# A change to a kernel

A Trainium2 kernel in Tile for eight cores. Each change is traced through the code before it is run; then its result is given, and at the end why.

## The inputs

From the reference program:

~~~python
D_MODEL = 1024
BATCH = 1
SEQ = 2048
DEPTH = 1
HEAD_DIM = 64
ATT_Q_HEADS = 6
ATT_KV_HEADS = 2
ATT_GROUP = ATT_Q_HEADS // ATT_KV_HEADS
RET_HEADS = 6
POOL_WIDTH = D_MODEL - (ATT_Q_HEADS + RET_HEADS) * HEAD_DIM
POOL_WINDOWS = (2, 4, 8, 16)
POOL_GROUPS = len(POOL_WINDOWS)
POOL_GROUP_WIDTH = POOL_WIDTH // POOL_GROUPS
WINDOW = 128
BLOCK = 128
RET_CHUNK = 128
N_BUCKETS = 32
MAX_DISTANCE = 128
D_FF = 4 * D_MODEL
RMS_EPS = 1e-6
ROPE_BASE = 10000.0
NEG_INF = -1e30
ATT_Q_W = ATT_Q_HEADS * HEAD_DIM
ATT_KV_W = ATT_KV_HEADS * HEAD_DIM
RET_W = RET_HEADS * HEAD_DIM
IN_SIZES = (ATT_Q_W, ATT_KV_W, ATT_KV_W, RET_W, RET_W, RET_W, RET_W, POOL_WIDTH)
IN_WIDTH = sum(IN_SIZES)
SPLIT_POINTS = tuple(int(v) for v in np.cumsum(IN_SIZES)[:-1])
MIX_WIDTH = ATT_Q_W + RET_W + POOL_WIDTH
kernel_name = "hybrid_swa_retention_pool_block"
_drawn_inputs = setup_float32
def setup_float32(seed: int = 0) -> dict:
    key = jax.random.key(0)
    ks = jax.random.split(key, 12)
    f32 = jnp.float32
    nrm = lambda k, s: jax.random.normal(k, s, dtype=f32)
    return {
        "x": nrm(ks[0], (BATCH, SEQ, D_MODEL)),
        "attn_norm_g": 1.0 + 0.1 * nrm(ks[1], (DEPTH, D_MODEL)),
        "w_in": nrm(ks[2], (DEPTH, D_MODEL, IN_WIDTH)) * D_MODEL ** -0.5,
        "attn_sinks": 0.5 * nrm(ks[3], (DEPTH, ATT_Q_HEADS)),
        "rel_bias": 0.5 * nrm(ks[4], (N_BUCKETS, ATT_Q_HEADS)),
        "pool_w": nrm(ks[5], (DEPTH, POOL_GROUPS, POOL_GROUP_WIDTH, POOL_GROUP_WIDTH)) * POOL_GROUP_WIDTH ** -0.5,
        "pool_scale": 1.0 + 0.1 * nrm(ks[6], (DEPTH, POOL_WIDTH)),
        "w_out": nrm(ks[7], (DEPTH, MIX_WIDTH, D_MODEL)) * MIX_WIDTH ** -0.5,
        "mlp_norm_g": 1.0 + 0.1 * nrm(ks[8], (DEPTH, D_MODEL)),
        "w_up": nrm(ks[9], (DEPTH, D_MODEL, D_FF)) * D_MODEL ** -0.5,
        "w_down": nrm(ks[10], (DEPTH, D_FF, D_MODEL)) * D_FF ** -0.5,
        "final_norm_g": 1.0 + 0.1 * nrm(ks[11], (D_MODEL,)),
    }
def setup_float32(seed=0):
    import zlib
    import numpy as np
    out = dict(_drawn_inputs(seed))
    spreads = {}
    factors = {'attn_sinks': 8.0}
    for name, (base, spread) in spreads.items():
        noise = np.random.default_rng([zlib.crc32(name.encode()), seed]).standard_normal(out[name].shape)
        drawn = base * np.exp(spread * noise) if base else spread * noise
        out[name] = __import__('jax').numpy.asarray(drawn.astype(out[name].dtype))
    for name, factor in factors.items():
        out[name] = (out[name] * factor).astype(out[name].dtype)
    return out
def setup_inputs():
    return {k: jnp.asarray(v).astype(jnp.bfloat16) for k, v in setup_float32(0).items()}
~~~

## The kernel

This version passes the check below.

~~~python
from contextlib import ExitStack
import ml_dtypes
import numpy as np
import concourse.bass as bass
from concourse.kernels.custom_comms.operand import DstId, remote_transfer
from concourse.libnrt import TRN2_NUM_CORES_PER_NODE, PhysicalAddress, get_dma_mask_from_physical, logical_to_physical_core_id
from concourse import mybir
from concourse.masks import make_identity
F32 = mybir.dt.float32
BF = mybir.dt.bfloat16
AF = mybir.ActivationFunctionType
ALU = mybir.AluOpType
AX = mybir.AxisListType
ET = mybir.EngineType
EPS = 1e-6
NEG = -8e30
GROUPS = [list(range(8))]
def _gather_routes(slot):
    phys = [logical_to_physical_core_id(lg, slot, trn_type="TRN2") for lg in range(TRN2_NUM_CORES_PER_NODE)]
    routes = {}
    for lg, ph in enumerate(phys):
        dst = phys[lg - lg % 8]
        routes[ph] = (lg % 8, dst, get_dma_mask_from_physical(ph, dst))
    total = {}
    for _, dst, mask in routes.values():
        total[dst] = total.get(dst, 0) + bin(mask).count("1")
    return {ph: r + (total[r[1]],) for ph, r in routes.items()}
def input_shard_spec():
    return {}
def _bf(a):
    return np.ascontiguousarray(np.asarray(a, np.float32).astype(ml_dtypes.bfloat16))
def _gammas():
    return 1.0 - 2.0 ** (-5.0 - np.arange(6, dtype=np.float64))
def _rot_table():
    inv = (1.0 / (np.float32(10000.0) ** np.linspace(0.0, 1.0, 32, dtype=np.float32))).astype(np.float32)
    ang = (np.arange(2048, dtype=np.float32)[:, None] * inv[None, :]).astype(np.float32).astype(np.float64)
    t = (np.arange(2048) % 256).astype(np.float64)[:, None] + 1.0
    g = _gammas()[None, :]
    dec = np.stack([0.125 * g ** (-t), g ** t], axis=1)
    trig = np.stack([np.cos(ang), np.sin(ang)], axis=1)
    tab = dec[:, :, None, :, None] * trig[:, None, :, None, :]
    return _bf(tab.reshape(2048, 768))
def _mask_table():
    j = np.arange(128)[:, None]
    i = np.arange(128)[None, :]
    return _bf(np.concatenate([(i >= j).astype(np.float32), np.eye(128)[::-1]], axis=1))
def _core_table():
    g = _gammas()
    tab = np.zeros((8, 128, 50), np.float64)
    for c in range(8):
        for p in range(3):
            for hh in range(2):
                d = g[2 * p + hh] ** (256.0 * (c - 4))
                tab[c, hh * 64:(hh + 1) * 64, p] = 1.0 / d
                tab[c, hh * 64:(hh + 1) * 64, 3 + p] = d
        tab[c, :, 6:6 + c] = 1.0
        for t, ws in enumerate(((2, 4), (8, 16))):
            for hh, w in enumerate(ws):
                n = np.arange(16) + 1.0
                cnt = np.minimum(n, w) if c == 0 else np.full(16, float(w))
                tab[c, hh * 64:(hh + 1) * 64, 14 + t * 16:30 + t * 16] = w / cnt
                tab[c, hh * 64:(hh + 1) * 64, 48 + t] = 1.0 / w
        tab[c, :, 46] = NEG if c == 0 else 0.0
        tab[c, :, 47] = 0.0 if c == 0 else 1.0
    return tab.reshape(1024, 50).astype(np.float32)
def _bucket_table():
    dist = 255 - np.arange(512)
    n = np.maximum(dist, 0)
    large = 16 + (np.log(np.maximum(n, 1) / 16) / np.log(128 / 16) * 16).astype(np.int64)
    b = np.where(n < 16, n, np.minimum(large, 31))
    tab = np.zeros((33, 512), np.float32)
    ok = (dist >= 0) & (dist < 128)
    tab[b[ok], np.arange(512)[ok]] = 8.0
    tab[32, ~ok] = NEG
    return _bf(tab)
def kernel(tc, ins, outs):
    nc = tc.nc
    v, s, g, pe, sy = nc.vector, nc.scalar, nc.gpsimd, nc.tensor, nc.sync
    x, out = ins["x"], outs[0]
    w_in, w_out, w_up, w_down = ins["w_in"], ins["w_out"], ins["w_up"], ins["w_down"]
    rot_d = nc.inline_tensor(_rot_table(), name="rot_tab")
    mask_d = nc.inline_tensor(_mask_table(), name="mask_tab")
    core_d = nc.inline_tensor(_core_table(), name="core_tab")
    buck_d = nc.inline_tensor(_bucket_table(), name="buck_tab")
    skew_d = nc.dram_tensor("skew", [6, 512], BF)
    with (
        tc.sbuf_pool(name="keep", bufs=1) as keep,
        tc.psum_pool(name="ps", bufs=8) as pp,
        tc.manual_schedule(engines={ET.PE, ET.DVE, ET.Activation, ET.Pool, ET.SP}),
    ):
        def bank(shape, dt=F32):
            return pp.tile(shape, dt, name="bk", tag="bk")
        x_sb = keep.tile([128, 2, 1024], BF, name="x_sb")
        yT = keep.tile([128, 8, 256], BF, name="yT")
        x1 = keep.tile([128, 2, 1024], F32, name="x1")
        def wchunk(k, n):
            return keep.tile([128, k, n], BF, name="wch", tag="wch", bufs=13, padded_shape=[128, 4096 // n, n] if 4096 % n == 0 else None)
        ident = keep.tile([128, 128], BF, name="ident")
        cols = keep.tile([128, 18], F32, name="cols")
        epsc = keep.tile([128, 1], F32, name="epsc")
        r2 = keep.tile([128, 2], F32, name="r2")
        with tc.sbuf_pool(name="early", bufs=1) as ep, tc.sbuf_pool(name="tmp", bufs=2) as tp:
            xp = ep.tile([128, 1024], BF, name="xp")
            xT = ep.tile([128, 8, 384], BF, name="xT")
            rows = ep.tile([18, 128], BF, name="rows")
            maskt = ep.tile([128, 256], BF, name="maskt")
            tri, flip = maskt[:, 0:128], maskt[:, 128:256]
            cot = ep.tile([128, 50], F32, name="cot")
            rot = ep.tile([128, 2, 2, 2, 192], BF, name="rot")
            brev = ep.tile([128, 2, 6, 256], BF, name="brev")
            sink = ep.tile([128, 6], BF, name="sink")
            nsink = ep.tile([128, 6], F32, name="nsink")
            pw = ep.tile([128, 2, 128], BF, name="pw")
            ones_b = ep.tile([128, 128], BF, name="ones_b")
            buck = ep.tile([33, 512], BF, name="buck")
            relb = ep.tile([33, 6], BF, name="relb")
            rvec = ep.tile([6, 512], BF, name="rvec")
            def load_in(eng, lo, hi, parts=1, between=()):
                tl = wchunk(8, hi - lo)
                kn = 8 // parts
                for c in range(parts):
                    if c:
                        between[c - 1]()
                    (eng if c == 0 else sy).dma_start(out=tl[:, c * kn:(c + 1) * kn, :], in_=w_in[0, c * kn * 128:(c + 1) * kn * 128, lo:hi].rearrange("(k p) n -> p k n", p=128))
                return tl
            def cols_of(tiles):
                def w(kt, a, b):
                    for lo, tl in tiles:
                        n = tl.shape[2]
                        if lo <= a and b <= lo + n:
                            return tl[:, kt, a - lo:b - lo]
                    raise AssertionError((a, b))
                return w
            zero = ep.tile([128, 512], BF, name="zero")
            v.memset(zero[:], 0.0)
            g.dma_start(out=relb[0:32, :], in_=ins["rel_bias"][:, :])
            g.memset(relb[32:33, :], 1.0)
            make_identity(nc, ident[:])
            regs = []
            def load_x():
                pid = sy.partition_id()
                tok0 = pid * 256
                tokp = (pid * 256 + 1920) % 2048
                regs.extend((pid, tok0, tokp))
                for b in range(2):
                    sy.dma_start(out=x_sb[:, b, :], in_=x[0, bass.ds(tok0 + b * 128, 128), :])
            def load_small():
                s.dma_start(out=buck[:], in_=buck_d[:, :])
                s.dma_start(out=rows[0:8, :], in_=ins["attn_norm_g"][0, :].rearrange("(k p) -> k p", p=128))
                s.preload_act_table_set("natural_log_exp_and_others")
                load_x()
            w0l = load_in(s, 0, 256, 2, (load_small,))
            pid, tok0, tokp = regs
            w0 = cols_of([(0, w0l), (256, load_in(sy, 256, 512))])
            v.memset(epsc[:], EPS)
            v.memset(ones_b[:], 1.0)
            sy.dma_start(out=xp[:], in_=x[0, bass.ds(tokp, 128), :])
            g.dma_start(out=maskt[:], in_=mask_d[:, :])
            g.dma_start(out=rows[8:16, :], in_=ins["mlp_norm_g"][0, :].rearrange("(k p) -> k p", p=128))
            g.dma_start(out=rows[16:18, :], in_=ins["pool_scale"][0, :].rearrange("(k p) -> k p", p=128))
            g.dma_start(out=sink[:], in_=ins["attn_sinks"][0, :].partition_broadcast(128))
            warm = bank([128, 512])
            def warm_up(n):
                for i in range(n):
                    pe.matmul(warm[:], lhsT=zero[:, 0:128], rhs=zero[:], start=True, stop=True)
            warm_up(6)
            pb = bank([6, 512])
            pe.matmul(pb[:], lhsT=relb[:], rhs=buck[:], start=True, stop=True)
            v.tensor_copy(out=rvec[:], in_=pb[:])
            sy.dma_start(out=cot[:], in_=core_d[bass.ds(pid * 128, 128), :])
            sy.dma_start(out=skew_d[:, :], in_=rvec[:])
            w2k = load_in(sy, 1024, 1408)
            sy.dma_start(out=brev[:, 1, :, :], in_=bass.AP(skew_d, 0, [[1, 128], [512, 6], [1, 256]]))
            sy.dma_start(out=rot[:].rearrange("p b k t n -> p b (k t n)"), in_=rot_d[bass.ds(tok0, 256), :].rearrange("(b p) n -> p b n", p=128))
            w2 = cols_of([(0, w2k), (384, load_in(sy, 1408, 1792))])
            w4 = cols_of([(0, load_in(sy, 2176, 2432))])
            w1 = cols_of([(0, load_in(sy, 512, 1024))])
            w3 = cols_of([(0, load_in(sy, 1792, 2176))])
            wot, wut, wdt = [], [], []
            def load_out(c):
                wot.append(wchunk(4, 1024))
                sy.dma_start(out=wot[c][:], in_=w_out[0, c * 512:(c + 1) * 512, :].rearrange("(k p) n -> p k n", p=128))
            def load_up(c):
                sy.dma_start(out=wut[c][:], in_=w_up[0, :, c * 512:(c + 1) * 512].rearrange("(k p) n -> p k n", p=128))
            def load_down(c):
                wdt.append(wchunk(4, 1024))
                sy.dma_start(out=wdt[c][:], in_=w_down[0, c * 512:(c + 1) * 512, :].rearrange("(k p) n -> p k n", p=128))
            load_out(0)
            pc = bank([128, 18], BF)
            pe.transpose(pc[:, 0:8], rows[0:8, :], ident[0:8, 0:8])
            v.tensor_copy(out=cols[:, 0:8], in_=pc[:, 0:8])
            def x_tile(b):
                return xp[:, :] if b == 0 else x_sb[:, b - 1, :]
            ssq = ep.tile([128, 3], F32, name="ssq")
            rinv = ep.tile([128, 3], F32, name="rinv")
            nrinv = ep.tile([128, 3], F32, name="nrinv")
            lnt = ep.tile([128, 3], F32, name="lnt")
            dg = ep.tile([128, 3, 2, 128], BF, name="dg")
            junk = tp.tile([128, 1024], BF, name="junk", tag="junk", bufs=1)
            junk1 = tp.tile([128, 1024], BF, name="junk1", tag="junk1", bufs=1)
            def row_scale(lo, hi):
                s.activation(out=lnt[:, lo:hi], in_=ssq[:, lo:hi], func=AF.Ln, scale=1.0 / 1024, bias=epsc[:])
                s.activation(out=rinv[:, lo:hi], in_=lnt[:, lo:hi], func=AF.Exp, scale=-0.5)
            def x_T(b, i):
                pt = bank([128, 4, 128], BF)
                for k in range(4):
                    pe.transpose(pt[:, k, :], x_tile(b)[:, (4 * i + k) * 128:(4 * i + k + 1) * 128], ident[:])
                return pt
            def x_T_out(b, i, pt, eng):
                if eng is v:
                    v.tensor_tensor(out=xT[:, 4 * i:4 * i + 4, b * 128:(b + 1) * 128], in0=pt[:],
                                    in1=cols[:, 4 * i:4 * i + 4].unsqueeze(2).to_broadcast([128, 4, 128]), op=ALU.mult)
                else:
                    for k in range(4):
                        kt = 4 * i + k
                        s.activation(out=xT[:, kt, b * 128:(b + 1) * 128], in_=pt[:, k, :], func=AF.Copy, scale=cols[:, kt:kt + 1])
            s.activation(out=junk[:], in_=x_tile(1), func=AF.Square, accum_out=ssq[:, 1:2])
            pts = {}
            for b in (1, 2):
                for i in range(2):
                    pts[b, i] = x_T(b, i)
            x_T_out(1, 0, pts[1, 0], v)
            x_T_out(1, 1, pts[1, 1], v)
            x_T_out(2, 0, pts[2, 0], s)
            x_T_out(2, 1, pts[2, 1], v)
            s.activation(out=junk[:], in_=x_tile(2), func=AF.Square, accum_out=ssq[:, 2:3])
            row_scale(1, 3)
            s.activation(out=junk[:], in_=x_tile(0), func=AF.Square, accum_out=ssq[:, 0:1])
            row_scale(0, 1)
            wdiag = ep.tile([128, 8, 128], BF, name="wdiag")
            g.memset(pw[:], 0.0)
            for t in range(2):
                for hh in range(2):
                    g.dma_start(out=pw[hh * 64:hh * 64 + 64, t, hh * 64:hh * 64 + 64], in_=ins["pool_w"][0, 2 * t + hh, :, :])
            g.tensor_tensor(out=wdiag[:], in0=ident[:].unsqueeze(1).to_broadcast([128, 8, 128]),
                            in1=cot[:, 6:14].unsqueeze(2).to_broadcast([128, 8, 128]), op=ALU.mult)
            pwA = ep.tile([128, 2, 128], BF, name="pwA")
            pwB = ep.tile([128, 2, 128], BF, name="pwB")
            rb = ep.tile([128, 384], F32, name="rb")
            kN = ep.tile([128, 384], BF, name="kN")
            kX = ep.tile([128, 384], BF, name="kX")
            qT = ep.tile([128, 3, 256], BF, name="qT")
            pq = [bank([128, 2, 256]), bank([128, 256])]
            def wmm(dst, w, lo, t0, t1=384):
                for kt in range(8):
                    pe.matmul(dst, lhsT=w(kt, lo, lo + 128), rhs=xT[:, kt, t0:t1], start=(kt == 0), stop=(kt == 7))
            prb = None
            def rb_diag(b):
                v.tensor_scalar(out=dg[:, b, 0, :], in0=ident[:], scalar1=rinv[:, b:b + 1], scalar2=None, op0=ALU.mult)
                v.scalar_tensor_tensor(out=dg[:, b, 1, :], in0=ident[:], scalar=rinv[:, b:b + 1], in1=dg[:, b, 0, :], op0=ALU.mult, op1=ALU.subtract)
            def rb_mm(b):
                for i in range(2):
                    pe.matmul(prb[:, b * 128:(b + 1) * 128], lhsT=ones_b[:], rhs=dg[:, b, i, :], start=(i == 0), stop=(i == 1))
            for b in (1, 2):
                rb_diag(b)
            for b in range(2):
                for j in range(2):
                    wmm(pq[0][:, j, b * 128:(b + 1) * 128], w0, j * 128, 128 + b * 128, 256 + b * 128)
            wmm(pq[1][:], w0, 256, 128)
            prb = bank([128, 384])
            for b in (1, 2):
                rb_mm(b)
            ppt = [x_T(0, i) for i in range(2)]
            s.copy(out=rb[:, 128:384], in_=prb[:, 128:384])
            x_T_out(0, 0, ppt[0], s)
            x_T_out(0, 1, ppt[1], v)
            v.tensor_tensor(out=qT[:, 0:2, :], in0=pq[0][:], in1=rb[:, 128:384].unsqueeze(1).to_broadcast([128, 2, 256]), op=ALU.mult)
            pka = bank([128, 384])
            wmm(pka[:, 128:384], w0, 384, 128)
            rb_diag(0)
            g.tensor_scalar(out=nrinv[:], in0=rinv[:], scalar1=-1.0, scalar2=None, op0=ALU.mult)
            v.tensor_tensor(out=kN[:, 128:384], in0=pka[:, 128:384], in1=rb[:, 128:384], op=ALU.mult)
            def tokmm(ps, b, w, lo, hi, kts=range(8)):
                for kt in kts:
                    pe.matmul(ps, lhsT=xT[:, kt, b * 128:(b + 1) * 128], rhs=w(kt, lo, hi), start=(kt == 0), stop=(kt == 7))
            pk = [None, None]
            pk[0] = bank([128, 384])
            tokmm(pk[0][:], 1, w2, 0, 384, range(4))
            wmm(pka[:, 0:128], w0, 384, 0, 128)
            rb_mm(0)
            s.copy(out=rb[:, 0:128], in_=prb[:, 0:128])
            v.tensor_tensor(out=qT[:, 2, :], in0=pq[1][:], in1=rb[:, 128:384], op=ALU.mult)
            v.tensor_tensor(out=kN[:, 0:128], in0=pka[:, 0:128], in1=rb[:, 0:128], op=ALU.mult)
            for kv in range(2):
                s.copy(out=kX[64 - kv * 64:128 - kv * 64, :], in_=kN[kv * 64:kv * 64 + 64, :])
            v.tensor_scalar(out=brev[:, 0, :, 0:128], in0=brev[:, 1, :, 0:128], scalar1=cot[:, 46:47], scalar2=None, op0=ALU.add)
            v.tensor_copy(out=brev[:, 0, :, 128:256], in_=brev[:, 1, :, 128:256])
            v.tensor_scalar(out=nsink[:], in0=sink[:], scalar1=-1.0, scalar2=None, op0=ALU.mult)
            units = [(hh, b, None) for b in (1, 0) for hh in range(2)] + [(hh, None, 2) for hh in range(2)]
            members = {u: ([(p, u[1]) for p in range(2)] if u[2] is None else [(2, b) for b in range(2)]) for u in units}
            sc = {}
            for i in range(0, 6, 2):
                for u in units[i:i + 2]:
                    hh, b, h2 = u
                    sc[u] = bank([128, 2, 256])
                    pe.matmul(sc[u][:], lhsT=flip, rhs=brev[:, b, hh:hh + 3:2, :] if h2 is None else brev[:, :, 4 + hh, :], start=True, stop=False)
                if i == 0:
                    tokmm(pk[0][:], 1, w2, 0, 384, range(4, 8))
                for m in range(2):
                    for u in units[i:i + 2]:
                        hh = u[0]
                        p, b = members[u][m]
                        lo = hh * 64
                        kk = kN if (2 * p + hh) // 3 == hh else kX
                        pe.matmul(sc[u][:, m, :], lhsT=qT[lo:lo + 64, p, b * 128:(b + 1) * 128],
                                  rhs=kk[lo:lo + 64, b * 128:b * 128 + 256], start=False, stop=(m == 1))
            mx = ep.tile([128, 2, 6], F32, name="mx")
            negm = ep.tile([128, 2, 6], F32, name="negm")
            den = ep.tile([128, 2, 6], F32, name="den")
            esk = ep.tile([128, 2, 6], F32, name="esk")
            def heads(tile_, u):
                hh, b, h2 = u
                return tile_[:, b, hh:hh + 3:2] if h2 is None else tile_[:, :, 4 + hh]
            prob = {}
            def softmax(u):
                hh, b, h2 = u
                nsk = nsink[:, hh:hh + 3:2] if h2 is None else nsink[:, 4 + hh:5 + hh].to_broadcast([128, 2])
                pr = ep.tile([128, 2, 256], BF, name=f"prob{units.index(u)}")
                v.tensor_reduce(out=heads(mx, u), in_=sc[u][:], axis=AX.X, op=ALU.max)
                v.scalar_tensor_tensor(out=heads(negm, u), in0=heads(mx, u), scalar=-0.125, in1=nsk, op0=ALU.mult, op1=ALU.min)
                for m in range(2):
                    p, bb = members[u][m]
                    h = 2 * p + hh
                    s.activation(out=pr[:, m, :], in_=sc[u][:, m, :], func=AF.Exp, scale=0.125, bias=negm[:, bb, h:h + 1], accum_out=den[:, bb, h:h + 1])
                prob[u] = pr
            vR = ep.tile([128, 2, 384], BF, name="vR")
            kR = ep.tile([128, 2, 384], BF, name="kR")
            qR = ep.tile([128, 2, 384], BF, name="qR")
            kRT = ep.tile([128, 3, 256], BF, name="kRT")
            qRT = ep.tile([128, 3, 256], BF, name="qRT")
            vA = ep.tile([128, 3, 128], BF, name="vA")
            def rotary(ps, b, which, dst):
                ta = tp.tile([128, 384], BF, name="rota", tag="rota")
                tb = tp.tile([128, 384], BF, name="rotb", tag="rotb")
                pv = ps.rearrange("p (a two) -> p a two", two=2)
                tav, tbv, dv = (t_.rearrange("p (a two) -> p a two", two=2) for t_ in (ta[:], tb[:], dst))
                cosv = rot[:, b, which, 0, :].unsqueeze(2).to_broadcast([128, 192, 2])
                v.scalar_tensor_tensor(out=tav, in0=pv, scalar=rinv[:, b + 1:b + 2], in1=cosv, op0=ALU.mult, op1=ALU.mult)
                for e in range(2):
                    v.scalar_tensor_tensor(out=tbv[:, :, e], in0=pv[:, :, 1 - e], scalar=rinv[:, b + 1:b + 2], in1=rot[:, b, which, 1, :], op0=ALU.mult, op1=ALU.mult)
                g.tensor_tensor(out=dv[:, :, 0], in0=tav[:, :, 0], in1=tbv[:, :, 0], op=ALU.subtract)
                g.tensor_tensor(out=dv[:, :, 1], in0=tav[:, :, 1], in1=tbv[:, :, 1], op=ALU.add)
            S_all = ep.tile([128, 8, 192], BF, name="S_all")
            coll = ExitStack()
            cc = coll.enter_context(tc.collective(replica_groups=GROUPS, shared_outs=[S_all[:]], sems=1))
            softmax(units[0])
            softmax(units[1])
            pk[1] = bank([128, 384])
            tokmm(pk[1][:], 2, w2, 0, 384)
            softmax(units[2])
            rotary(pk[0][:], 0, 0, kR[:, 0, :])
            softmax(units[3])
            rotary(pk[1][:], 1, 0, kR[:, 1, :])
            for b in range(2):
                pv_ = bank([128, 384])
                tokmm(pv_[:], b + 1, w2, 384, 768)
                softmax(units[4 + b])
                s.activation(out=vR[:, b, :], in_=pv_[:], func=AF.Copy, scale=rinv[:, b + 1:b + 2])
            u_ = ep.tile([128, 2, 272], BF, name="u_")
            s2 = ep.tile([128, 2, 272], F32, name="s2")
            s4 = ep.tile([128, 272], F32, name="s4")
            s8 = ep.tile([128, 272], F32, name="s8")
            win = ep.tile([128, 2, 256], BF, name="win")
            def vq(b):
                pvq = bank([128, 512])
                tokmm(pvq[:], b + 1, w1, 0, 512)
                s.activation(out=vA[:, b + 1, :], in_=pvq[:, 0:128], func=AF.Copy, scale=rinv[:, b + 1:b + 2])
                rotary(pvq[:, 128:512], b, 1, qR[:, b, :])
            pT = {}
            def prob_T(u, eng):
                pt = bank([128, 2, 2, 128], BF)
                for m in range(2):
                    for jb in range(2):
                        pe.transpose(pt[:, m, jb, :], prob[u][:, m, jb * 128:(jb + 1) * 128], ident[:])
                t_ = ep.tile([128, 2, 2, 128], BF, name=f"pT{units.index(u)}")
                if eng is s:
                    s.copy(out=t_[:], in_=pt[:])
                else:
                    v.tensor_copy(out=t_[:], in_=pt[:])
                pT[u] = t_
            def rT(src, dst, b, eng):
                pt = bank([128, 3, 128], BF)
                for p in range(3):
                    pe.transpose(pt[:, p, :], src[:, b, p * 128:(p + 1) * 128], ident[:])
                if eng is s:
                    s.copy(out=dst[:, :, b * 128:(b + 1) * 128], in_=pt[:])
                else:
                    v.tensor_copy(out=dst[:, :, b * 128:(b + 1) * 128], in_=pt[:])
            gz = ep.tile([128, 2, 384], BF, name="gz")
            gn = ep.tile([128, 2, 384], F32, name="gn")
            pg = [None, None]
            def gate_in(b):
                pg[b] = bank([128, 384])
                tokmm(pg[b][:], b + 1, w3, 0, 384)
                v.tensor_scalar(out=gn[:, b, :], in0=pg[b][:], scalar1=nrinv[:, b + 1:b + 2], scalar2=40.0, op0=ALU.mult, op1=ALU.min)
            def gate_act(b, i):
                if i == 0:
                    s.activation(out=gn[:, b, :], in_=gn[:, b, :], func=AF.Exp)
                elif i == 1:
                    s.activation(out=gn[:, b, :], in_=gn[:, b, :], func=AF.Ln, bias=1.0)
                else:
                    s.activation(out=gn[:, b, :], in_=gn[:, b, :], func=AF.Exp, scale=-1.0)
            def gate_out(b):
                v.scalar_tensor_tensor(out=gz[:, b, :], in0=pg[b][:], scalar=rinv[:, b + 1:b + 2], in1=gn[:, b, :], op0=ALU.mult, op1=ALU.mult)
            y = ep.tile([128, 2, 768], BF, name="y")
            st_ = ep.tile([128, 6, 384], BF, name="st_")
            def inner(p):
                pss = [bank([128, 384]), bank([128, 384])]
                for hh in range(2):
                    lo = hh * 64
                    pe.matmul(pss[hh][:, 0:256], lhsT=kRT[lo:lo + 64, p, 0:128], rhs=qRT[lo:lo + 64, p, 0:256], start=True, stop=True)
                for hh in range(2):
                    lo = hh * 64
                    pe.matmul(pss[hh][:, 256:384], lhsT=kRT[lo:lo + 64, p, 128:256], rhs=qRT[lo:lo + 64, p, 128:256], start=True, stop=True)
                for hh in range(2):
                    h = 2 * p + hh
                    dst = st_[:, h, :].rearrange("p (a n) -> p a n", a=3)
                    src = pss[hh][:].rearrange("p (a n) -> p a n", a=3)
                    v.tensor_tensor(out=dst[:, 0:3:2, :], in0=src[:, 0:3:2, :], in1=tri.unsqueeze(1).to_broadcast([128, 2, 128]), op=ALU.mult)
                    s.copy(out=dst[:, 1, :], in_=src[:, 1, :])
            def att_out(b):
                po = bank([128, 6, 64])
                for u in units:
                    hh, ub, h2 = u
                    if h2 is None and ub != b:
                        continue
                    for m in range(2):
                        p, bb = members[u][m]
                        if bb != b:
                            continue
                        h = 2 * p + hh
                        for jb in range(2):
                            pe.matmul(po[:, h, :], lhsT=pT[u][:, m, jb, :], rhs=vA[:, b + jb, (h // 3) * 64:(h // 3) * 64 + 64], start=(jb == 0), stop=(jb == 1))
                v.tensor_tensor(out=y[:, b, 0:384].rearrange("p (h d) -> p h d", h=6), in0=po[:],
                                in1=den[:, b, :].unsqueeze(2).to_broadcast([128, 6, 64]), op=ALU.mult)
            def y_T(b, part, eng):
                pt = bank([128, 3, 128], BF)
                for p in range(3):
                    c = part * 384 + p * 128
                    pe.transpose(pt[:, p, :], y[:, b, c:c + 128], ident[:])
                dst = yT[:, part * 3:part * 3 + 3, b * 128:(b + 1) * 128]
                if eng is s:
                    s.copy(out=dst, in_=pt[:])
                else:
                    v.tensor_copy(out=dst, in_=pt[:])
            sq = [ep.tile([128, 6, 64], F32, name=f"sq{b}") for b in range(2)]
            ms = ep.tile([128, 2, 6], F32, name="ms")
            rpo = {}
            def ret_mm(b):
                po = rpo[b] = bank([128, 6, 64])
                for p in range(3):
                    pe.matmul(po[:, 2 * p:2 * p + 2, :].rearrange("p a b -> p (a b)"), lhsT=qRT[:, p, b * 128:(b + 1) * 128], rhs=Rb[:, p, :], start=True, stop=False)
                    for h in (2 * p, 2 * p + 1):
                        for jb in range(b + 1):
                            c = 256 if (b, jb) == (1, 1) else b * 128
                            pe.matmul(po[:, h, :], lhsT=st_[:, h, c:c + 128], rhs=vR[:, jb, h * 64:h * 64 + 64], start=False, stop=(jb == b and h % 2 == 1))
            def ret_sq(b):
                s.activation(out=sq[b][:], in_=rpo[b][:], func=AF.Square)
                v.tensor_reduce(out=ms[:, b, :], in_=sq[b][:], axis=AX.X, op=ALU.add)
            def ret_ms(b):
                s.activation(out=ms[:, b, :], in_=ms[:, b, :], func=AF.Ln, scale=1.0 / 64, bias=epsc[:])
                s.activation(out=ms[:, b, :], in_=ms[:, b, :], func=AF.Exp, scale=-0.5)
            def ret_scale(b):
                po = rpo[b]
                v.tensor_tensor(out=y[:, b, 384:768].rearrange("p (h d) -> p h d", h=6), in0=po[:], in1=ms[:, b, :].unsqueeze(2).to_broadcast([128, 6, 64]), op=ALU.mult)
                v.tensor_tensor(out=y[:, b, 384:768], in0=y[:, b, 384:768], in1=gz[:, b, :], op=ALU.mult)
            ph = {}
            def proj(b, n, kts, last):
                if (b, n) not in ph:
                    ph[b, n] = bank([128, 512])
                for i, kt in enumerate(kts):
                    pe.matmul(ph[b, n][:], lhsT=yT[:, kt, b * 128:(b + 1) * 128], rhs=wot[kt // 4][:, kt % 4, n * 512:(n + 1) * 512],
                              start=(i == 0 and not last), stop=(last and i == len(kts) - 1))
            prob_T(units[0], s)
            prob_T(units[1], v)
            prob_T(units[2], s)
            prob_T(units[3], v)
            vq(0)
            pu = bank([128, 3, 128])
            for p in range(3):
                for b in range(2):
                    pe.matmul(pu[:, p, :], lhsT=kR[:, b, p * 128:(p + 1) * 128], rhs=vR[:, b, p * 128:(p + 1) * 128], start=(b == 0), stop=(b == 1))
            S_own = ep.tile([128, 3, 64], BF, name="S_own")
            for hh in range(2):
                lo = hh * 64
                v.tensor_tensor(out=S_own[lo:lo + 64, :, :], in0=pu[lo:lo + 64, :, lo:lo + 64], in1=cot[lo:lo + 64, 0:3].unsqueeze(2).to_broadcast([64, 3, 64]), op=ALU.mult)
            inc = cc.remote_dma_broadcast_einops(S_all[:], S_own[:].rearrange("p a b -> p (a b)"), remote_sem=cc.sems[0], repeat="R p f -> S p R f")
            load_out(1)
            for c in range(8):
                wut.append(wchunk(8, 512))
                if c == 0:
                    g.memset(wut[0][0:1, 0, 0:1], 0.0)
                load_up(c)
            for c in range(8):
                load_down(c)
            pc = bank([128, 18], BF)
            pe.transpose(pc[:], rows[:], ident[0:18, 0:18])
            v.tensor_copy(out=cols[:, 8:18], in_=pc[:, 8:18])
            Rb = ep.tile([128, 3, 128], BF, name="Rb")
            g.memset(Rb[:], 0.0)
            prob_T(units[4], s)
            prob_T(units[5], s)
            v.tensor_tensor(out=esk[:], in0=negm[:], in1=nsink[:].unsqueeze(1).to_broadcast([128, 2, 6]), op=ALU.subtract)
            s.activation(out=esk[:], in_=esk[:], func=AF.Exp)
            vq(1)
            v.tensor_tensor(out=den[:], in0=den[:], in1=esk[:], op=ALU.add)
            v.reciprocal(out=den[:], in_=den[:])
            cc.wait_inc(cc.sems[0], inc, acquire=[S_all[:]])
            coll.close()
            pvp = bank([128, 128])
            tokmm(pvp[:], 0, w1, 0, 128)
            s.activation(out=vA[:, 0, :], in_=pvp[:], func=AF.Copy, scale=rinv[:, 0:1])
            rT(kR, kRT, 0, s)
            rT(kR, kRT, 1, s)
            for t in range(2):
                pup = bank([128, 272])
                wmm(pup[:], w4, t * 128, 112)
                v.tensor_tensor(out=u_[:, t, :], in0=pup[:], in1=rb[:, 112:384], op=ALU.mult)
            g.tensor_scalar(out=u_[:, :, 0:16], in0=u_[:, :, 0:16], scalar1=cot[:, 47:48], scalar2=None, op0=ALU.mult)
            g.tensor_tensor(out=s2[:, :, 1:272], in0=u_[:, :, 1:272], in1=u_[:, :, 0:271], op=ALU.add)
            g.tensor_tensor(out=pwA[:], in0=pw[:], in1=cot[:, 48:50].unsqueeze(2).to_broadcast([128, 2, 128]), op=ALU.mult)
            g.tensor_scalar(out=pwB[:], in0=pw[:], scalar1=-1.0, scalar2=None, op0=ALU.mult)
            g.tensor_tensor(out=s4[:, 3:272], in0=s2[:, 1, 3:272], in1=s2[:, 1, 1:270], op=ALU.add)
            g.tensor_tensor(out=win[64:128, 0, :], in0=s2[64:128, 0, 16:272], in1=s2[64:128, 0, 14:270], op=ALU.add)
            g.tensor_tensor(out=win[0:64, 1, :], in0=s4[0:64, 16:272], in1=s4[0:64, 12:268], op=ALU.add)
            g.tensor_tensor(out=s8[64:128, 7:272], in0=s4[64:128, 7:272], in1=s4[64:128, 3:268], op=ALU.add)
            g.tensor_tensor(out=win[64:128, 1, :], in0=s8[64:128, 16:272], in1=s8[64:128, 8:264], op=ALU.add)
            g.tensor_copy(out=win[0:64, 0, :], in_=s2[0:64, 0, 16:272])
            g.tensor_tensor(out=win[:, :, 0:16], in0=win[:, :, 0:16], in1=cot[:, 14:46].rearrange("p (t n) -> p t n", t=2), op=ALU.mult)
            rT(qR, qRT, 0, v)
            rT(qR, qRT, 1, s)
            att_out(0)
            att_out(1)
            for p in range(3):
                inner(p)
            gate_in(0)
            pR = bank([128, 3, 64])
            for r in range(8):
                pe.matmul(pR[:].rearrange("p a b -> p (a b)"), lhsT=wdiag[:, r, :], rhs=S_all[:, r, :], start=(r == 0), stop=(r == 7))
            for hh in range(2):
                lo = hh * 64
                v.tensor_tensor(out=Rb[lo:lo + 64, :, lo:lo + 64], in0=pR[lo:lo + 64, :, :], in1=cot[lo:lo + 64, 3:6].unsqueeze(2).to_broadcast([64, 3, 64]), op=ALU.mult)
            for i in range(3):
                gate_act(0, i)
            y_T(0, 0, v)
            y_T(1, 0, v)
            gate_in(1)
            ret_mm(0)
            ret_mm(1)
            gate_out(0)
            ret_sq(0)
            gate_act(1, 0)
            ret_sq(1)
            gate_act(1, 1)
            ret_ms(0)
            gate_act(1, 2)
            ret_ms(1)
            ret_scale(0)
            gate_out(1)
            ret_scale(1)
            for n in range(2):
                proj(0, n, (0, 1, 2), False)
            pm = bank([128, 2, 256])
            for t in range(2):
                pe.matmul(pm[:, t, :], lhsT=pwA[:, t, :], rhs=win[:, t, :], start=True, stop=False)
                pe.matmul(pm[:, t, :], lhsT=pwB[:, t, :], rhs=u_[:, t, 16:272], start=False, stop=True)
            for t in range(2):
                s.activation(out=yT[:, 6 + t, :], in_=pm[:, t, :], func=AF.Copy, scale=cols[:, 16 + t:17 + t])
            for n in range(2):
                proj(1, n, (0, 1, 2), False)
            y_T(0, 1, s)
            y_T(1, 1, v)
        with tc.sbuf_pool(name="late", bufs=1, reuse_waits="tile") as lp:
            x1b = lp.tile([128, 2, 1024], BF, name="x1b", tag="x1b")
            x1T = lp.tile([128, 8, 256], BF, name="x1T")
            aT = lp.tile([128, 32, 256], BF, name="aT")
            ss2 = lp.tile([128, 2], F32, name="ss2")
            junk2 = lp.tile([128, 1024], BF, name="junk2")
            pieces = ((0, 128, 1), (128, 64, 2), (192, 32, 4), (224, 32, 4))
            got = [lp.tile([128, 8, 1024 // ng], BF, name=f"got{i}") for i, (_, _, ng) in enumerate(pieces)]
            gfc = {ng: lp.tile([128, 1024 // ng], BF, name=f"gf{ng}") for ng in (1, 2, 4)}
            pair = {ng: lp.tile([128, 128], F32, name=f"pair{ng}") for ng in (2, 4)}
            x1p = lp.tile([128, 2, 1024], BF, name="x1p")
            rr2 = lp.tile([128, 2], F32, name="rr2")
            r2c = lp.tile([128, 4], F32, name="r2c")
            lr2c = lp.tile([128, 4], F32, name="lr2c")
            for ng in (1, 2, 4):
                m, w = 128 // ng, 1024 // ng
                for q in range(ng):
                    g.dma_start(out=gfc[ng][q * m:q * m + m, :], in_=ins["final_norm_g"][q * w:(q + 1) * w].partition_broadcast(m))
            for ng in (2, 4):
                m = 128 // ng
                for q in range(ng):
                    g.tensor_scalar(out=pair[ng][q * m:q * m + m, :].rearrange("p (a b) -> p a b", a=ng),
                                    in0=ident[q * m:q * m + m, q * m:q * m + m].unsqueeze(1).to_broadcast([m, ng, m]),
                                    scalar1=1.0 / 1024, scalar2=None, op0=ALU.mult)
            def x1_T(b, n):
                pt = bank([128, 4, 128], BF)
                for k in range(4):
                    kt = n * 4 + k
                    pe.transpose(pt[:, k, :], x1b[:, b, kt * 128:(kt + 1) * 128], ident[:])
                v.tensor_tensor(out=x1T[:, n * 4:n * 4 + 2, b * 128:(b + 1) * 128], in0=pt[:, 0:2, :],
                                in1=cols[:, 8 + n * 4:10 + n * 4].unsqueeze(2).to_broadcast([128, 2, 128]), op=ALU.mult)
                for k in range(2, 4):
                    kt = n * 4 + k
                    s.activation(out=x1T[:, kt, b * 128:(b + 1) * 128], in_=pt[:, k, :], func=AF.Copy, scale=cols[:, 8 + kt:9 + kt])
            def x1_out(b, n):
                sl = slice(n * 512, (n + 1) * 512)
                v.tensor_tensor(out=x1[:, b, sl], in0=ph[b, n][:], in1=x_sb[:, b, sl], op=ALU.add)
                s.copy(out=x1b[:, b, sl], in_=x1[:, b, sl])
            for i, (b, n) in enumerate(((0, 0), (0, 1), (1, 0), (1, 1))):
                proj(b, n, (6, 7, 3, 4, 5), True)
                x1_out(b, n)
                if i in (1, 2):
                    x1_T(0, i - 1)
            def up(pz, t2, t0, t1):
                for t in range(2):
                    c = (t2 * 2 + t) * 128
                    for kt in range(8):
                        pe.matmul(pz[:, t, t0:t1], lhsT=wut[c // 512][:, kt, c % 512:c % 512 + 128], rhs=x1T[:, kt, t0:t1], start=(kt == 0), stop=(kt == 7))
            def relu2(pz, t2):
                rl = lp.tile([128, 2, 256], F32, name="rl", tag="rl", bufs=3)
                s.activation(out=rl[:], in_=pz[:], func=AF.Relu)
                v.tensor_tensor(out=aT[:, t2 * 2:t2 * 2 + 2, :], in0=pz[:], in1=rl[:], op=ALU.mult)
            pzs = [bank([128, 2, 256]) for _ in range(3)]
            up(pzs[0], 0, 0, 128)
            x1_T(1, 0)
            up(pzs[1], 1, 0, 128)
            x1_T(1, 1)
            up(pzs[2], 2, 0, 128)
            for b in range(2):
                s.activation(out=junk2[:], in_=x1[:, b, :], func=AF.Square, accum_out=ss2[:, b:b + 1])
            for t2 in range(3):
                up(pzs[t2], t2, 128, 256)
                relu2(pzs[t2], t2)
            v.tensor_scalar(out=rr2[:], in0=ss2[:], scalar1=1.0 / 1024, scalar2=EPS, op0=ALU.mult, op1=ALU.add)
            v.reciprocal(out=r2[:], in_=rr2[:])
            g.tensor_scalar(out=x1[:, 1, :], in0=x1[:, 1, :], scalar1=rr2[:, 1:2], scalar2=None, op0=ALU.mult)
            g.tensor_copy(out=x1p[:, 0, :], in_=x1[:, 1, :])
            g.tensor_tensor(out=x1p[:, 1, :], in0=x1[:, 1, :], in1=x1p[:, 0, :], op=ALU.subtract)
            for t2 in range(3, 16):
                pz = bank([128, 2, 256])
                up(pz, t2, 0, 256)
                relu2(pz, t2)
            for i, (t0, m, ng) in enumerate(pieces):
                for q in range(ng if i else 0):
                    p0, b = t0 % 128, t0 // 128
                    g.tensor_copy(out=r2c[q * m:q * m + m, i:i + 1], in_=r2[p0:p0 + m, b:b + 1])
            s.activation(out=lr2c[:, 1:4], in_=r2c[:, 1:4], func=AF.Ln)
            obs = [lp.tile([128, 1024 // ng], BF, name=f"ob{i}") for i, (_, _, ng) in enumerate(pieces)]
            st3 = [lp.tile([128, 4], F32, name=f"st{i}") for i in range(len(pieces))]
            tgs = [lp.tile([128, 1024 // ng], F32, name=f"tg{i}") for i, (_, _, ng) in enumerate(pieces)]
            def down(i, mid=None):
                t0, m, ng = pieces[i]
                w = 1024 // ng
                if i == 0:
                    pds = [bank([128, 512]), bank([128, 512])]
                else:
                    pds = [bank([128, w])]
                for k2 in range(2 if i else 0):
                    for n in range(ng):
                        pe.matmul(pds[0][n * m:n * m + m, :], lhsT=ident[:, t0 - 128:t0 - 128 + m], rhs=x1p[:, k2, n * w:(n + 1) * w], start=(k2 == 0), stop=False)
                for kt in range(32):
                    if kt == 14 and mid is not None:
                        mid()
                    for n in range(max(ng, 2)):
                        o = pds[n][:] if i == 0 else pds[0][n * m:n * m + m, :]
                        ww = 512 if i == 0 else w
                        pe.matmul(o, lhsT=aT[:, kt, t0:t0 + m], rhs=wdt[kt // 4][:, kt % 4, n * ww:(n + 1) * ww], start=(i == 0 and kt == 0), stop=(kt == 31))
                if i:
                    s.activation(out=junk2[:, 0:w], in_=pds[0][:], func=AF.Square, scale=r2c[:, i:i + 1], accum_out=st3[i][:, 0:1])
                    v.tensor_tensor(out=tgs[i][:], in0=pds[0][:], in1=gfc[ng][:], op=ALU.mult)
                    return
                x2 = lp.tile([128, 1024], F32, name="x2", tag="x1b")
                for n, pd in enumerate(pds):
                    sl = slice(n * 512, (n + 1) * 512)
                    v.scalar_tensor_tensor(out=x2[:, sl], in0=pd[:], scalar=r2[:, 0:1], in1=x1[:, 0, sl], op0=ALU.mult, op1=ALU.add)
                    s.activation(out=junk2[:, sl], in_=x2[:, sl], func=AF.Square, accum_out=st3[i][:, n:n + 1])
                    v.tensor_tensor(out=tgs[i][:, sl], in0=x2[:, sl], in1=gfc[ng][:, sl], op=ALU.mult)
            def scale(i):
                t0, m, ng = pieces[i]
                st = st3[i]
                if i == 0:
                    v.tensor_tensor(out=st[:, 2:3], in0=st[:, 0:1], in1=st[:, 1:2], op=ALU.add)
                    s.activation(out=st[:, 2:3], in_=st[:, 2:3], func=AF.Ln, scale=1.0 / 1024, bias=epsc[:])
                else:
                    pn = bank([128, 2])
                    pe.matmul(pn[:, 0:1], lhsT=pair[ng][:], rhs=st[:, 0:1], start=True, stop=True)
                    s.activation(out=st[:, 2:3], in_=pn[:, 0:1], func=AF.Ln, bias=epsc[:])
                s.activation(out=st[:, 3:4], in_=st[:, 2:3], func=AF.Exp, scale=-0.5, bias=lr2c[:, i:i + 1] if i else 0.0)
                h = 512 // ng
                v.tensor_scalar(out=obs[i][:, 0:h], in0=tgs[i][:, 0:h], scalar1=st[:, 3:4], scalar2=None, op0=ALU.mult)
                s.activation(out=obs[i][:, h:2 * h], in_=tgs[i][:, h:2 * h], func=AF.Copy, scale=st[:, 3:4])
            down(0)
            scale(0)
            down(1)
            down(2, lambda: scale(1))
            down(3, lambda: scale(2))
            scale(3)
            routes = [_gather_routes(slot) for slot in range(2)]
            with tc.collective(replica_groups=GROUPS, shared_outs=[t_[:] for t_ in got], sems=len(pieces)) as cc:
                for arm in tc.SwitchCoreId([ET.Pool, ET.SP, ET.Activation], n=256):
                    rank, dst, mask, total = routes[arm.node_id_4 & 1][arm.pa.phys]
                    pa = PhysicalAddress.from_phys(dst)
                    for i, (t0, m, ng) in enumerate(pieces):
                        cc.remote_dma_fused([remote_transfer(dst_ids=[DstId(rid=pa.rid, pnc=pa.pnc)], dma_engine_mask=mask,
                                                             remote_sem=cc.sems[i].sem, src=obs[i][:], dst=got[i][:, rank, :])])
                        if rank == 0:
                            w = 1024 // ng
                            cc.wait_inc(cc.sems[i], total, acquire=[got[i][:]])
                            ov = out[0, :, :].rearrange("(r t) n -> t r n", r=8)[t0:t0 + m]
                            for q in range(ng):
                                (sy, s)[q % 2 if i == len(pieces) - 1 else 0].dma_start(out=ov[:, :, q * w:(q + 1) * w], in_=got[i][q * m:q * m + m, :, :])
~~~

## The check

Each version is built for the chip and then run in the instruction-level simulator with its race detector on. The run must end, and the outputs must be finite and agree with the reference within bounds. A version can fail by a data race, a semaphore race, a deadlock, NaN or inf, wrong values, a read of memory that it has not written, or a refusal by the build. The simulator fills memory that was never written with NaN and refuses most reads of bytes that still belong to an earlier tile. Tile gives a tile its slot at its first write; tiles of one tag take their slots in the order in which the code first writes them, while other ready work may be reordered; a deadlock over slots is found when the kernel is built.

## Change 1, to the kernel above

~~~diff
--- before.py
+++ after.py
@@ -22,8 +22,9 @@
         dst = phys[lg - lg % 8]
         routes[ph] = (lg % 8, dst, get_dma_mask_from_physical(ph, dst))
     total = {}
-    for _, dst, mask in routes.values():
-        total[dst] = total.get(dst, 0) + bin(mask).count("1")
+    for ph, (_, dst, mask) in routes.items():
+        if ph != dst:
+            total[dst] = total.get(dst, 0) + bin(mask).count("1")
     return {ph: r + (total[r[1]],) for ph, r in routes.items()}
 def input_shard_spec():
     return {}
@@ -111,7 +112,7 @@
             sink = ep.tile([128, 6], BF, name="sink")
             nsink = ep.tile([128, 6], F32, name="nsink")
             pw = ep.tile([128, 2, 128], BF, name="pw")
-            ones_b = ep.tile([128, 128], BF, name="ones_b")
+            ones_f = ep.tile([128, 128], F32, name="ones_f")
             buck = ep.tile([33, 512], BF, name="buck")
             relb = ep.tile([33, 6], BF, name="relb")
             rvec = ep.tile([6, 512], BF, name="rvec")
@@ -153,7 +154,7 @@
             pid, tok0, tokp = regs
             w0 = cols_of([(0, w0l), (256, load_in(sy, 256, 512))])
             v.memset(epsc[:], EPS)
-            v.memset(ones_b[:], 1.0)
+            v.memset(ones_f[:], 1.0)
             sy.dma_start(out=xp[:], in_=x[0, bass.ds(tokp, 128), :])
             g.dma_start(out=maskt[:], in_=mask_d[:, :])
             g.dma_start(out=rows[8:16, :], in_=ins["mlp_norm_g"][0, :].rearrange("(k p) -> k p", p=128))
@@ -195,7 +196,7 @@
             rinv = ep.tile([128, 3], F32, name="rinv")
             nrinv = ep.tile([128, 3], F32, name="nrinv")
             lnt = ep.tile([128, 3], F32, name="lnt")
-            dg = ep.tile([128, 3, 2, 128], BF, name="dg")
+            dg = ep.tile([128, 3, 128], F32, name="dg")
             junk = tp.tile([128, 1024], BF, name="junk", tag="junk", bufs=1)
             junk1 = tp.tile([128, 1024], BF, name="junk1", tag="junk1", bufs=1)
             def row_scale(lo, hi):
@@ -244,22 +245,15 @@
             def wmm(dst, w, lo, t0, t1=384):
                 for kt in range(8):
                     pe.matmul(dst, lhsT=w(kt, lo, lo + 128), rhs=xT[:, kt, t0:t1], start=(kt == 0), stop=(kt == 7))
-            prb = None
-            def rb_diag(b):
-                v.tensor_scalar(out=dg[:, b, 0, :], in0=ident[:], scalar1=rinv[:, b:b + 1], scalar2=None, op0=ALU.mult)
-                v.scalar_tensor_tensor(out=dg[:, b, 1, :], in0=ident[:], scalar=rinv[:, b:b + 1], in1=dg[:, b, 0, :], op0=ALU.mult, op1=ALU.subtract)
-            def rb_mm(b):
-                for i in range(2):
-                    pe.matmul(prb[:, b * 128:(b + 1) * 128], lhsT=ones_b[:], rhs=dg[:, b, i, :], start=(i == 0), stop=(i == 1))
             for b in (1, 2):
-                rb_diag(b)
+                v.tensor_scalar(out=dg[:, b, :], in0=ident[:], scalar1=rinv[:, b:b + 1], scalar2=None, op0=ALU.mult)
             for b in range(2):
                 for j in range(2):
                     wmm(pq[0][:, j, b * 128:(b + 1) * 128], w0, j * 128, 128 + b * 128, 256 + b * 128)
             wmm(pq[1][:], w0, 256, 128)
             prb = bank([128, 384])
             for b in (1, 2):
-                rb_mm(b)
+                pe.matmul(prb[:, b * 128:(b + 1) * 128], lhsT=ones_f[:], rhs=dg[:, b, :], start=True, stop=True)
             ppt = [x_T(0, i) for i in range(2)]
             s.copy(out=rb[:, 128:384], in_=prb[:, 128:384])
             x_T_out(0, 0, ppt[0], s)
@@ -267,7 +261,7 @@
             v.tensor_tensor(out=qT[:, 0:2, :], in0=pq[0][:], in1=rb[:, 128:384].unsqueeze(1).to_broadcast([128, 2, 256]), op=ALU.mult)
             pka = bank([128, 384])
             wmm(pka[:, 128:384], w0, 384, 128)
-            rb_diag(0)
+            v.tensor_scalar(out=dg[:, 0, :], in0=ident[:], scalar1=rinv[:, 0:1], scalar2=None, op0=ALU.mult)
             g.tensor_scalar(out=nrinv[:], in0=rinv[:], scalar1=-1.0, scalar2=None, op0=ALU.mult)
             v.tensor_tensor(out=kN[:, 128:384], in0=pka[:, 128:384], in1=rb[:, 128:384], op=ALU.mult)
             def tokmm(ps, b, w, lo, hi, kts=range(8)):
@@ -277,7 +271,7 @@
             pk[0] = bank([128, 384])
             tokmm(pk[0][:], 1, w2, 0, 384, range(4))
             wmm(pka[:, 0:128], w0, 384, 0, 128)
-            rb_mm(0)
+            pe.matmul(prb[:, 0:128], lhsT=ones_f[:], rhs=dg[:, 0, :], start=True, stop=True)
             s.copy(out=rb[:, 0:128], in_=prb[:, 0:128])
             v.tensor_tensor(out=qT[:, 2, :], in0=pq[1][:], in1=rb[:, 128:384], op=ALU.mult)
             v.tensor_tensor(out=kN[:, 0:128], in0=pka[:, 0:128], in1=rb[:, 0:128], op=ALU.mult)
@@ -699,15 +693,20 @@
             scale(3)
             routes = [_gather_routes(slot) for slot in range(2)]
             with tc.collective(replica_groups=GROUPS, shared_outs=[t_[:] for t_ in got], sems=len(pieces)) as cc:
-                for arm in tc.SwitchCoreId([ET.Pool, ET.SP, ET.Activation], n=256):
+                for arm in tc.SwitchCoreId([ET.Pool, ET.SP], n=256):
                     rank, dst, mask, total = routes[arm.node_id_4 & 1][arm.pa.phys]
                     pa = PhysicalAddress.from_phys(dst)
+                    if rank == 0:
+                        cc.wait_entry_barrier(synchronizes=[t_[:] for t_ in got])
                     for i, (t0, m, ng) in enumerate(pieces):
-                        cc.remote_dma_fused([remote_transfer(dst_ids=[DstId(rid=pa.rid, pnc=pa.pnc)], dma_engine_mask=mask,
-                                                             remote_sem=cc.sems[i].sem, src=obs[i][:], dst=got[i][:, rank, :])])
+                        if rank == 0:
+                            g.tensor_copy(out=got[i][:, 0, :], in_=obs[i][:])
+                        else:
+                            cc.remote_dma_fused([remote_transfer(dst_ids=[DstId(rid=pa.rid, pnc=pa.pnc)], dma_engine_mask=mask,
+                                                                 remote_sem=cc.sems[i].sem, src=obs[i][:], dst=got[i][:, rank, :])])
                         if rank == 0:
                             w = 1024 // ng
                             cc.wait_inc(cc.sems[i], total, acquire=[got[i][:]])
                             ov = out[0, :, :].rearrange("(r t) n -> t r n", r=8)[t0:t0 + m]
                             for q in range(ng):
-                                (sy, s)[q % 2 if i == len(pieces) - 1 else 0].dma_start(out=ov[:, :, q * w:(q + 1) * w], in_=got[i][q * m:q * m + m, :, :])
+                                sy.dma_start(out=ov[:, :, q * w:(q + 1) * w], in_=got[i][q * m:q * m + m, :, :])
~~~

### Trace

1. Hunks in order.
 - `_gather_routes`: `total` now skips the entry with `ph == dst`.
 - `ones_b` (BF) becomes `ones_f` (F32, [128,128]); its `v.memset` follows.
 - `dg` changes from [128,3,2,128] BF to [128,3,128] F32.
 - `rb_diag`, `rb_mm` and `prb = None` go. Diagonals are one `v.tensor_scalar` per block; `prb` columns take one fp32 matmul per block.
 - Block 0 gets the same two edits further down.
 - Tail: the switch lists Pool and SP only. Rank 0 calls `cc.wait_entry_barrier`, copies `obs[i]` into `got[i][:, 0, :]` on Pool instead of sending, and issues all output DMAs from `sy`.

2. Names. Is a removed name still read? `ones_b` occurred in the declaration, the memset and `rb_mm`; all three are changed. `rb_diag` and `rb_mm` were called for blocks 1, 2 and then 0; all calls are replaced. `prb = None` only served the closure; `prb = bank([128, 384])` still precedes its first matmul.

3. Space. `ones_f` takes 512 bytes a partition against 256; `dg` takes 3·128·4 = 1536 against 3·2·128·2 = 1536. The early pool grows by 256 bytes. Is that near the limit?
 - `keep`: x_sb 4096, yT 4096, x1 8192, 13 weight slots of 8192 = 106496, ident 256, small tiles about 100; about 123.2 kB.
 - early plus tmp: xp 2048, xT 6144, rot 3072, brev 6144, prob 6144, pT 6144, st_ 4608, vR/kR/qR 4608, kRT/qRT 3072, S_all 3072, gz/gn/y 7680, sq 3072, u_/s2/s4/s8/win 6464, tmp 7168 and the rest; about 86.0 kB with the new 512.
 - Together this is about 209.2 kB, plus some 300 bytes of padding, against about 212,800.
 - late: got 32768, aT 16384, tgs 8192, rl 6144, x1b, x1T, x1p and obs 4096 each, gf 3584, junk2 2048, pair 1024; about 86.5 kB plus padding, unchanged by the diff.
 The early set stays at or below the late set's height, so the space fits.

4. The fp32 matmul. Are its operands legal? Both `lhsT=ones_f[:]` and `rhs=dg[:, b, :]` are F32 in SBUF, N = 128, output 128 fp32 columns in one bank. The kernel already runs an fp32 pair with `pair[ng]` and `st[:, 0:1]`, both F32. The `tensor_scalar` reads BF `ident`, an F32 `rinv` column per partition, and writes F32: an ordinary SBUF vector operation.

5. Values of `rb`. Column j of block b is the sum over partitions of 1.0·ident[p,j]·rinv[p,b], one nonzero term, so rinv[j,b]. Before, two BF parts were meant to add up to it; now one fp32 product gives it directly. No accuracy is lost.

6. Order around `prb`. Blocks 1 and 2 write columns 128:256 and 256:384 with start and stop both set; block 0 writes 0:128 later. Does the later start damage earlier columns? The Trainium skill's PSUM page says first_mm clears bits over the bank, not data, and no group there is still open. The bank conflict between the PE write and `s.copy(out=rb[:, 128:384], ...)` falls to Tile's bank-level dependencies, for the matmul names the same tile. Each `dg` block is written before its matmul: 1 and 2 before the `wmm` calls, 0 after `wmm(pka[:, 128:384], ...)` and before its own matmul. `rinv[:, 0:1]` comes from `row_scale(0, 1)` earlier.

7. Counts on `cc.sems[i]`. `dst = phys[lg - lg % 8]`; for lg % 8 = 0 this is `ph` itself, so each group drops exactly one sender. Senders are ranks 1 to 7 with their masks; rank 0 waits for the popcount sum over those seven. First piece: seven transfers into `got[0][:, 1..7, :]`. Pieces 1 to 3 repeat it on their own semaphores. If rank 0 still sent, the threshold could be met early; the `if rank == 0` / `else` removes that send. Each `total[r[1]]` key still exists, since seven cores feed each dst.

8. The entry barrier. Can rank 0 now miss it, having no send? The explicit call `cc.wait_entry_barrier(synchronizes=[t_[:] for t_ in got])` stands before the loop, once, in rank 0's arm. Other arms still send through `remote_dma_fused`, whose handling is as before. No arm waits on a rank 0 send: only rank 0 executes `wait_inc`. The peers' sends depend on their own `obs` and the entry, so no cycle shows.

9. The local copy. `g.tensor_copy(out=got[i][:, 0, :], in_=obs[i][:])` has shapes [128, 1024/ng] on both sides, BF, SBUF to SBUF; Pool may do this, and Pool is listed in the switch. `obs[i]` is written by `v` and `s` in `scale(i)`, halves 0:h and h:2h with h = 512/ng, the whole width. Peers write slots 1 to 7, disjoint from slot 0.

10. Does the output DMA see slot 0? It is issued from `sy` and reads `got[i][...]` over all eight slots. The local copy is an ordinary tracked write of the same tile, and `wait_inc(..., acquire=[got[i][:]])` names the whole tile after it. A Pool wait alone is not a completion signal by the skill's PSUM page, so the question is whether the copy is awaited. The copy is a producer of bytes that the acquire and the DMA touch, so Tile's read-after-write and write-after-write tracking covers it. For the last piece, ng = 4, the four DMAs read partitions q·32 to q·32+31 of that tile under the same dependency.

11. Activation's absence. The old arm used `s` for odd q in the last piece; those DMAs now go to `sy`. No other instruction in the arm names `s`, so an engine outside the switch has nothing to do in it. The reads of ACT's half of `obs[i]` need only a wait on its semaphore.

12. Weighing. The fp32 broadcast is legal and at least as exact; the semaphore sum matches the seven remaining senders. The riskiest new access is Pool's write to the shared tile slot `got[i][:, 0, :]`, disjoint from the peers' slots 1 to 7 and closed by the tracked tile dependency before the `sy` DMA. The builder's inner handling of the barrier is not printed, which leaves some doubt. The forecast is a pass.

Verdict before the run: it passes the check (chance of passing: 77 in 100).

### Result

The version passed the check.

## Why change 1 passed

A near version deadlocked:

~~~text
concourse.bass_interp.DeadlockException: Deadlock detected!
 Core 0 deadlocked waiting for Sem97 (barrier_Pool_Activation_PE_DVE_SP_release), sem=0 is_ge 1 in instruction I-8967
 Core 0 deadlocked waiting for Sem97 (barrier_Pool_Activation_PE_DVE_SP_release), sem=0 is_ge 1 in instruction I-8969
~~~

From that version to this one:

~~~diff
--- before.py
+++ after.py
@@ -23,5 +23,5 @@
         routes[ph] = (lg % 8, dst, get_dma_mask_from_physical(ph, dst))
     total = {}
-    for _, dst, mask in routes.values():
+    for ph, (_, dst, mask) in routes.items():
         if ph != dst:
             total[dst] = total.get(dst, 0) + bin(mask).count("1")
~~~

The place most easily broken is the count on `cc.sems[i]`. Rank 0 no longer sends to itself: it copies `obs[i][:]` into `got[i][:, 0, :]` on Pool, so only ranks 1 to 7 raise the semaphore. `cc.wait_inc(cc.sems[i], total, acquire=[got[i][:]])` must therefore announce seven senders' mask bits. The line `if ph != dst:` drops the self entry, but it needs `ph` to be the sender of the entry being counted. The header `for ph, (_, dst, mask) in routes.items():` binds it.

With `for _, dst, mask in routes.values():`, `ph` is whatever the earlier `for lg, ph in enumerate(phys)` left: the last core of the list. A node has 16 chips of 8 cores, by the Trainium skill's page Trainium Architecture — The Big Picture, so its logical number is 127; that is not a multiple of 8, and the core is never a `dst`. Nothing is skipped and the total keeps rank 0's own mask, which nobody sends. `cc.wait_inc` only declares the count; the output DMAs that read `got[i]` wait for it, and the kernel's end waits too. The count never arrives, and core 0 likely stands at the closing barrier, as the message's `barrier_Pool_Activation_PE_DVE_SP_release` at 0 suggests. Only core 0 is named, and it is a receiver. Slot 0 needs no count: the Pool copy is a tracked write of the tile that the `sy` DMA reads.

The trace in hindsight. The forecast was right. Step 7 decided it, by matching seven senders to the total, though it did not single out the rebinding of `ph`, the line the near version lacks. Step 8 is false in "only rank 0 executes `wait_inc`": `wait_inc` executes nothing by default; it declares a count that rank 0's later readers of `got[i]` and the kernel's end wait for. Step 10 asked whether "A Pool wait alone" shows the copy done; the PSUM page says this of an increment on a trailing nop, not of a wait, there is no Pool wait here, and the tile dependency is what orders the copy before the `sy` DMA. Steps 8 and 10 rested on the unprinted working of the barrier and the acquire; the pass settles both for the simulator only. The totals in step 3 are rounded sums, settled by the build.

To carry over. When a receiver stops sending to itself and copies locally, recount the announced increments sender by sender, and check that the name used to skip the self entry is bound by that very loop rather than left over from an earlier one.
